# A change to a kernel

A Trainium2 kernel in raw Bass. Each change is traced through the code before it is run; then its result is given, and at the end why.

## The inputs

From the reference program:

~~~python
D_MODEL = 1024
BATCH = 1
SEQ = 1024
DEPTH = 1
DEC_BATCH = 8
DEC_SEQ = 1
PAST_LEN = 512
PAGE_SIZE = 128
D_MIX = D_MODEL
D_GROUP = D_MIX // 4
HEAD_DIM = D_GROUP // 4
H_FOX = D_GROUP // HEAD_DIM
H_NSA = D_GROUP // HEAD_DIM
G_NSA = 2
H_MEM = D_GROUP // HEAD_DIM
D_FOX = H_FOX * HEAD_DIM
D_NSA = H_NSA * HEAD_DIM
D_POOL = D_GROUP
D_MEMX = H_MEM * HEAD_DIM
KV_NSA = G_NSA * HEAD_DIM
POOL_WINDOWS = (2, 4, 8, 16)
N_POOL_GROUPS = len(POOL_WINDOWS)
POOL_GW = D_POOL // N_POOL_GROUPS
POOL_BUF = max(POOL_WINDOWS) - 1
N_MEM = 256
NSA_BLOCK = 64
NSA_TOPN = 16
NSA_WINDOW = 512
NSA_CMP_HID = 256
Q_BLOCK = 128
FGT_BIAS_MEAN = 3.0
RMS_EPS = 1e-6
NEG_INF = -1e30
FORCE_SCORE = 1e4
D_IN = 3 * D_FOX + H_FOX + D_NSA + 6 * KV_NSA + 3 * H_NSA + D_POOL + D_MEMX + D_MIX
kernel_name = "hymba_fox_nsa_pool_decoder_step"
F32 = jnp.float32
_drawn_inputs = setup_inputs
def setup_inputs(seed: int = 0) -> dict:
    key = jax.random.key(seed)
    k = jax.random.split(key, 24)
    n_pages = PAST_LEN // PAGE_SIZE
    n_used = DEC_BATCH * n_pages
    n_phys = n_used + max(1, n_used // 4)
    w_buf = min(NSA_WINDOW, PAST_LEN)
    def nrm(kk, shape, s=1.0):
        return s * jax.random.normal(kk, shape, F32)
    return {
        "x_prompt": nrm(k[0], (BATCH, SEQ, D_MODEL)),
        "x_sample": nrm(k[1], (DEC_BATCH, DEC_SEQ, D_MODEL)),
        "cache_fox_kv": nrm(k[2], (DEPTH, n_phys, PAGE_SIZE, 2, H_FOX, HEAD_DIM)),
        "cache_fox_lf": jax.nn.log_sigmoid(FGT_BIAS_MEAN + nrm(k[3], (DEPTH, n_phys, PAGE_SIZE, H_FOX))),
        "cache_nsa_kv": nrm(k[4], (DEPTH, n_phys, PAGE_SIZE, 4, G_NSA, HEAD_DIM)),
        "state_nsa_win": nrm(k[5], (DEPTH, DEC_BATCH, w_buf, 2, G_NSA, HEAD_DIM)),
        "state_pool": nrm(k[6], (DEPTH, DEC_BATCH, POOL_BUF, D_POOL)),
        "cache_mem_kv": nrm(k[7], (DEPTH, DEC_BATCH, N_MEM, 2, H_MEM, HEAD_DIM)),
        "page_table": jax.random.permutation(k[8], n_phys)[:n_used].reshape(DEC_BATCH, n_pages).astype(jnp.int32),
        "mem_prompt": nrm(k[9], (BATCH, N_MEM, D_MODEL)),
        "norm_g": 1.0 + nrm(k[10], (DEPTH, D_MODEL), 0.05),
        "w_in": nrm(k[11], (DEPTH, D_MODEL, D_IN), D_MODEL ** -0.5),
        "b_fgt": FGT_BIAS_MEAN + nrm(k[12], (DEPTH, H_FOX), 0.5),
        "nsa_pe": nrm(k[13], (DEPTH, 2, NSA_BLOCK, HEAD_DIM), 0.1),
        "nsa_w1": nrm(k[14], (DEPTH, 2, NSA_BLOCK * HEAD_DIM, NSA_CMP_HID), (NSA_BLOCK * HEAD_DIM) ** -0.5),
        "nsa_w2": nrm(k[15], (DEPTH, 2, NSA_CMP_HID, HEAD_DIM), (NSA_CMP_HID / 2.0) ** -0.5),
        "pool_w": nrm(k[16], (DEPTH, N_POOL_GROUPS, POOL_GW, POOL_GW), POOL_GW ** -0.5),
        "pool_scale": 1.0 + nrm(k[17], (DEPTH, D_POOL), 0.1),
        "w_mem_kv": nrm(k[18], (DEPTH, D_MODEL, 2 * D_MEMX), D_MODEL ** -0.5),
        "w_out": nrm(k[19], (DEPTH, D_MIX, D_MODEL), D_MIX ** -0.5),
        "final_g": 1.0 + nrm(k[20], (D_MODEL,), 0.05),
    }
def setup_inputs(seed=0):
    import zlib
    import numpy as np
    out = dict(_drawn_inputs(seed))
    spreads = {}
    factors = {'cache_fox_lf': 4.847, 'nsa_pe': 4.883}
    for name, (base, spread) in spreads.items():
        noise = np.random.default_rng([zlib.crc32(name.encode()), seed]).standard_normal(out[name].shape)
        drawn = base * np.exp(spread * noise) if base else spread * noise
        out[name] = jnp.asarray(drawn.astype(out[name].dtype))
    for name, factor in factors.items():
        out[name] = (out[name] * factor).astype(out[name].dtype)
    return out
~~~

## The kernel

This version passes the check below. Parts that the changes do not touch are left out, as marked.

~~~python
from contextlib import ExitStack
import concourse.bass as bass
from concourse import mybir
F32 = mybir.dt.float32
F32R = mybir.dt.float32r
BF16 = mybir.dt.bfloat16
I32 = mybir.dt.int32
ALU = mybir.AluOpType
ACT = mybir.ActivationFunctionType
AX = mybir.AxisListType
P = 128
D = 1024
KC = D // P
T = 1024
NB = 8
TT = T + NB
NQ = T // P
H = 4
DH = 64
SCALE = DH ** -0.5
NEG = -1e30
EPS = 1e-6
PAST = 512
NPG = PAST // P
NMEM = 256
WIN_T = 512 // P
CH = TT // 3
BLK = 64
NCB = T // BLK
SCB = PAST // BLK
SLOPES = [2.0 ** (-8.0 * (h + 1) / H) for h in range(H)]
POOLW = (2, 4, 8, 16)
R_PROMPT = 2 * NCB
R_ALL = R_PROMPT + 2 * NB * SCB
NJ = BLK // 2
C_FOXQ, C_FOXK, C_FOXV, C_F = 0, 256, 512, 768
C_NSAQ, C_NSAKV, C_G, C_POOL, C_MEMQ, C_Z = 772, 1028, 1796, 1808, 2064, 2320
TILES = [("memk", 0, 0), ("memk", 1, 128), ("memv", 0, 256), ("memv", 1, 384),
# ... lines 39 to 47 left out
AT = {(w, j): m for m, (w, j, _) in enumerate(TILES)}
DVE_TAKES = [sum(1 for w, _, _ in TILES[:m] if w not in ("z", "gate")) for m in range(NT + 1)]
VSI = {("foxv", 0): 0, ("foxv", 1): 1, ("kc", 0): 2, ("vc", 0): 3, ("vs", 0): 4, ("vw", 0): 5,
       ("pool", 0): 6, ("pool", 1): 7}
KNI = {"foxk": 0, "ks": 4, "kw": 6}
QNI = {"foxq": 0, "nsaq": 4, "memq": 8}
# ... lines 54 to 60 stand in the diff
           for h in range(H) for i in order[i2:i2 + 2]]
    both = [u for a, b in zip(sel, win) for u in (a, b)]
    return mem, fox, both
MEM_U, FOX_U, NSA_U = attention_units()
UNITS = MEM_U + FOX_U + NSA_U
# ... lines 66 to 84 left out
         ("pool_map", 0), ("project", 24), ("sample_new", 0), ("project", 25), ("pool_map", 1), ("sample_keys", 0),
         ("sample_values", 0), ("mix", 0)]
# ... lines 87 to 98 stand in the diff
    return g // 2
def build(nc, x_p, x_s, c_fox, c_lf, c_nsa, st_win, st_pool, c_mem, ptab, mem_p, norm_g, w_in, b_f, pe_, w1,
# ... lines 101 to 103 left out
    with ExitStack() as ctx:
        def sb(name, shape, dt=F32):
            return ctx.enter_context(nc.sbuf_tensor(name, shape, dt))
        def sem(name):
            return ctx.enter_context(nc.semaphore(name))
# ... lines 109 to 114 left out
        AUG = sb("AUG", [P, 8, TT])
        XT = sb("XT", [P, TT])
        NAT = sb("NAT", [P, NQ * 512])
        VW = sb("VW", [P, NQ * P])
        KW = sb("KW", [P, 4 * P])
        PP = sb("PP", [P, 4 * 1024])
        OB = sb("OB", [P, 4096 + NJ * (R_ALL + 1)])
        ident = sb("ident", [P, P])
# ... lines 123 to 130 left out
        stat = sb("stat", [P, 64])
# ... lines 132 to 164 left out
        woh = HH[:, 0:KC * D].rearrange("p (k t) -> p k t", k=KC)
        wol = HL[:, 0:KC * D].rearrange("p (k t) -> p k t", k=KC)
        mth, mtl = hh[:, :, T - NMEM:T], hl[:, :, T - NMEM:T]
        TH = WH[:, :, :, :].rearrange("p s k c -> p (s k c)")
        TL = WL[:, :, :, :].rearrange("p s k c -> p (s k c)")
        nat = NAT[:, :].rearrange("p (t c) -> p t c", t=NQ)
# ... lines 171 to 176 stand in the diff
        gbc = OB[:, 6144:7168]
        def pair_slot(q):
            if q < 16:
                where = PP[:, q * 256:(q + 1) * 256]
            elif 20 <= q < 28:
                where = NAT[:, (q - 20) * 512 + 256:(q - 19) * 512]
            else:
                where = VW[:, q % 4 * 256:(q % 4 + 1) * 256]
            return where.rearrange("p (a c) -> p a c", a=2)
        w1s = PP[:, :].rearrange("p (s j e) -> p s j e", s=2, j=8)
        HS = KW[:, 0:2 * R_ALL].rearrange("p (a r) -> p a r", a=2)
        PS = ctx.enter_context(nc.psum_tensor("PS", [P, 8, 512], F32))
        def bk(i):
            return PS[:, i, :]
        def flat(b0, blocks):
            if blocks <= 4:
                return bk(b0)[:, 0:blocks * P]
            return PS[:, b0:b0 + 2, :].rearrange("p a c -> p (a c)")[:, 0:blocks * P]
        G2 = NAT[:, 0:2048].rearrange("p (s c) -> p s c", s=2)
# ... lines 196 to 234 left out
        s_eva = sem("s_eva")
# ... lines 236 to 240 left out
        s_S = sem("s_S")
        s_nm = sem("s_nm")
        s_P = sem("s_P")
        s_pT = sem("s_pT")
# ... lines 245 to 250 stand in the diff
        s_pb = sem("s_pb")
        s_v = sem("s_v")
# ... lines 253 to 256 left out
        s_aug = sem("s_aug")
# ... lines 258 to 280 left out
        s_g = sem("s_g")
# ... lines 282 to 322 left out
        X = OB[:, OT0:OT0 + PAST + 1]
# ... lines 324 to 337 left out
        def _(pe):
            mm, tr = nc.tensor.matmul, nc.tensor.transpose
# ... lines 340 to 371 left out
            def project(m):
# ... lines 373 to 375 left out
                if m >= 2:
                    pe.wait_ge(s_eva, m - 1)
# ... lines 378 to 398 left out
            def taken(m):
                pe.wait_ge(s_eva, m + 1)
                pe.wait_ge(s_evd, DVE_TAKES[m + 1])
            def natural(m):
                what = TILES[m][0]
                taken(m)
                halves = {"memk": ((0,), (1,)), "memv": ((0,), (1,)), "kw": ((4, 5), (6, 7))}.get(
                    what, (range(4), range(4, 8)))
# ... lines 407 to 414 stand in the diff
                        else:
                            last = tr(out[:, n * P:(n + 1) * P], XT[:, t * P:(t + 1) * P], ident[:, :])
# ... lines 417 to 429 stand in the diff
                slot = {"fox": 4 + h, "sel": 4 + h // 2, "win": 6 + h // 2}[what]
                masks = {nk - 1: m_diag}
# ... lines 432 to 442 left out
            def transpose_p(u):
                nk = UNITS[u][4]
                pe.wait_ge(s_P, u + 1)
# ... lines 446 to 453 left out
            def weigh_v(u):
                what, h, i, k0, nk = UNITS[u]
                if even(G0[u + 1]):
                    pe.wait_ge(s_cD, even(G0[u + 1]))
                if odd(G0[u + 1]):
# ... lines 459 to 472 stand in the diff
                         "win": vw[:, t, (h // 2) * DH:(h // 2 + 1) * DH]}[what]
                    last = mm(bk(6 + u % 2)[:, 0:DH],
                              PP[:, 2048 + prob_slot(u) + b * P:2048 + prob_slot(u) + (b + 1) * P], v,
                              start=(b == 0), stop=(b == nk - 1))
                last.then_inc(s_pv, 1)
# ... lines 478 to 484 stand in the diff
                    transpose_p(u)
                    if u > u0:
                        weigh_v(u - 1)
                    if u + n < u1:
                        scores(u + n)
                weigh_v(u1 - 1)
                pe.wait_ge(s_on, u1)
                if even(G0[u1]):
                    pe.wait_ge(s_cD, even(G0[u1]))
                if odd(G0[u1]):
                    pe.wait_ge(s_cA, odd(G0[u1]))
# ... lines 496 to 505 left out
            def compress(kind):
                out = job_d()
                tr(out[:, 0:NJ], pes[:, kind, :], ident[64:96, 64:96]).then_inc(s_TD, 1)
# ... lines 509 to 552 left out
            def forget_t():
                pe.wait_ge(s_lf, 1)
                for half in range(2):
                    out = job_d()
                    for t in range(4):
# ... lines 558 to 564 stand in the diff
                for i in range(NQ):
                    for h in range(H):
                        last = mm(out[:, (4 * i + h) * NCB:(4 * i + h + 1) * NCB],
                                  AUG[0:DH + 2, h, i * P:(i + 1) * P], KCa[:, h // 2, :], start=True, stop=True)
# ... lines 569 to 585 left out
            def pool_last(j):
                taken(21 + j)
                out = job_d()
                tr(out[0:15, 0:P], PP[:, j * 1056 + T:j * 1056 + T + 15], ident[:, :]).then_inc(s_TD, 1)
# ... lines 590 to 666 left out
            def sample_values():
# ... lines 668 to 676 left out
                tr(out[0:NB * SCB, P:P + 32], XC[0:32, 16:16 + NB * SCB], ident[0:32, 0:32]).then_inc(s_TD, 1)
# ... lines 678 to 706 left out
            def values_new():
# ... lines 708 to 710 left out
                mm(PS[32:64, 6, 0:P], PTc[:, :], VCs[:, :], start=False, stop=True)
                mm(PS[64:96, 6, 0:P], PTn[:, 64:96], VNEW[:, 5 * P:6 * P], start=True, stop=True).then_inc(s_vn, 1)
            def values_turn():
                pe.wait_ge(s_vt, 1)
                mm(bk(7)[0:DH, 0:96], OACC[:, :], SELM[:, :], start=True, stop=True).then_inc(s_vo, 1)
# ... lines 716 to 722 stand in the diff
            def mix():
                jobs_taken()
# ... lines 725 to 727 left out
                pe.wait_ge(s_wol, KC)
# ... lines 729 to 747 left out
            for step, n in STEPS:
                if step == "item":
                    if n == 0:
                        pe.wait_ge(s_pc, 1)
# ... lines 752 to 762 left out
                elif step == "attend":
                    if n == 0:
                        taken(6)
# ... lines 766 to 772 stand in the diff
                        attend(len(MEM_U) + len(FOX_U), len(UNITS))
                elif step == "gates":
# ... lines 775 to 802 left out
        def _(act):
            act1 = nc.scalar.activation
            nA, own = [0], [0]
            def link(ins):
                own[0] += 1
                ins.then_inc(s_a, 1)
                act.wait_ge(s_a, own[0])
# ... lines 810 to 815 left out
            def copy(out, in_, scale=None):
                if scale is None:
                    return act1(out, in_, ACT.Copy)
                return act1(out, in_, ACT.Copy, scale=scale)
            def square(i):
# ... lines 821 to 823 left out
                if j == 0:
                    act.wait_ge(s_pc, 1)
# ... lines 826 to 830 left out
            def hi(i):
# ... lines 832 to 834 left out
                dst = mth[:, :, i * P:(i + 1) * P] if i < 2 else hh[:, :, (i - 2) * P:(i - 2) * P + rows]
                copy(dst, src).then_inc(s_hi, 1)
            def take(m):
# ... lines 838 to 841 left out
                news = PS[0:DH, 3 * s + 2, CH - NB:CH]
                cut = lambda ap: ap.rearrange("p (c t) -> p c t", c=3)
                if what == "gate":
                    act.wait_ge(s_TD, mark["natural", 3][1])
                    copy(cut(XT[0:16, :]), PS[0:16, 3 * s:3 * s + 3, 0:CH]).then_inc(s_eva, 1)
# ... lines 847 to 853 stand in the diff
                        act.wait_ge(s_TD, 3)
# ... lines 855 to 861 stand in the diff
                    copy(cut(AUG[0:DH, slot, :]), src).then_inc(s_eva, 1)
                else:
                    copy(VS[0:DH, VSI[what, j], :], news)
                    if what == "pool":
                        copy(cut(PP[0:DH, j * 1056 + 15:j * 1056 + 15 + TT]), src).then_inc(s_eva, 1)
                    else:
                        xt_free(act, m)
                        copy(cut(XT[0:DH, :]), src).then_inc(s_eva, 1)
            def take_chunk(m, c):
# ... lines 871 to 874 left out
                act1(AUG[:, TILES[m][1], c * CH:(c + 1) * CH], bk(1 + c)[:, 0:CH],
                     ACT.Silu).then_inc(s_eva if c == 2 else s_zt, 1)
            def natural(m):
                what, j, _ = TILES[m]
                out = job()
                nat_free(act, m)
# ... lines 881 to 888 stand in the diff
                        if u >= n:
# ... lines 890 to 899 stand in the diff
                            act1(PP[:, c:c + nk * P], flat(score_bank(u), nk), ACT.Exp, bias=stat[:, k:k + 1],
                                 accum_out=stat[:, 16 + k:17 + k]).then_inc(s_P, 1)
                    v = u - n + 1
                    if v >= u0:
                        for g in range(G0[v], G0[v + 1]):
                            if g % 2:
                                act.wait_ge(s_pT, g + 1)
                                if v >= n:
                                    act.wait_ge(s_pv, v - n + 1)
                                c = 4 * (g - G0[v])
# ... lines 910 to 915 stand in the diff
            const(bfb[:, :], b_f.partition_broadcast(P))
            const(pes[:, :, :], pe_[0].rearrange("k (j r) d -> j k (r d)", r=2))
# ... lines 918 to 922 left out
            for step, n in STEPS:
# ... lines 924 to 938 left out
                elif step == "gates":
                    act.wait_ge(s_fgv, 1)
                    act1(fga[:, :, 0:H], fga[:, :, 0:H], ACT.Exp, scale=-1.0)
                    act1(fga[:, :, H:16], FG[:, :, H:16], ACT.Exp, scale=-1.0).then_inc(s_fga, 1)
                    act.wait_ge(s_fga, 1)
                    act1(fga[:, :, 0:H], fga[:, :, 0:H], ACT.Ln, bias=1.0).then_inc(s_fga, 1)
                elif step == "compress":
                    act.wait_ge(s_eva, AT["vc" if n else "kc", 0] + 1)
# ... lines 947 to 962 left out
                elif step == "cmp_scores":
                    act.wait_ge(s_cmv, 1)
                    act1(PP[:, 0:512], PP[:, 0:512], ACT.Exp).then_inc(s_cma, 1)
# ... lines 966 to 997 left out
                elif step == "sample_values":
# ... lines 999 to 1009 left out
                    for j in range(KC):
                        act.wait_ge(s_wo[j % 4], 16 * (j // 4 + 1))
                        copy(woh[:, :, j * P:(j + 1) * P], wo_raw(j)).then_inc(s_woh, 1)
                elif step == "mix":
                    def hi_part(t):
                        cols = NB if t == NQ else P
                        act.wait_ge(s_g, t + 1)
                        if t >= 2:
                            act.wait_ge(s_y, t - 1)
                        gg = G2[:, t % 2, :].rearrange("p (k c) -> p k c", k=KC)[:, :, 0:cols]
                        hv = TH[:, (t % 2) * 1024:(t % 2 + 1) * 1024].rearrange("p (k c) -> p k c", k=KC)[:, :, 0:cols]
                        copy(hv, gg).then_inc(s_gh, 1)
# ... lines 1022 to 1035 left out
        def _(dve):
            v = nc.vector
            nD, own = [0], [0]
            def link(ins):
                own[0] += 1
                ins.then_inc(s_v, 1)
                dve.wait_ge(s_v, own[0])
# ... lines 1043 to 1048 left out
            def normalise(i):
# ... lines 1050 to 1058 left out
                v.scalar_tensor_tensor(out=xn[0:rows, j % 2, :], in0=xr[0:rows, i % 4, :],
                                       scalar=rms[0:rows, 16 + j:17 + j], in1=gbc[0:rows, :],
                                       op0=ALU.mult, op1=ALU.mult).then_inc(s_xn, 1)
# ... lines 1062 to 1071 left out
            def take(m):
# ... lines 1073 to 1076 left out
                dve.wait_ge(s_proj, m + 1)
                src = PS[DH:P, 3 * s:3 * s + 3, 0:CH]
# ... lines 1079 to 1085 stand in the diff
                        dve.wait_ge(s_TD, 3)
# ... lines 1087 to 1093 stand in the diff
                    last = v.tensor_copy(cut(AUG[0:DH, slot, :]), src)
                else:
# ... lines 1096 to 1105 left out
            def natural(m):
# ... lines 1107 to 1109 left out
                n = {"memk": 1, "memv": 1, "kw": 2}.get(what, 4)
                dst, c = nat_place(what, j)
                done(v.tensor_copy(dst[:, n:2 * n, c:c + P], out[:, 0:n * P].rearrange("p (t c) -> p t c", c=P)))
            def negmax(u):
# ... lines 1114 to 1136 stand in the diff
                link(v.reciprocal(r, stat[:, 16 + u % 8:17 + u % 8]))
                if what == "fox":
                    v.tensor_scalar(dst, src, r, None, ALU.mult).then_inc(s_on, 1)
                else:
                    g = H + 3 * h + (1 if what == "sel" else 2)
# ... lines 1142 to 1152 stand in the diff
                            if u >= n:
                                dve.wait_ge(s_pv, u - n + 1)
                            c = 4 * (g - G0[u])
                            blocks = min(4, UNITS[u][4] - c)
                            o = 2048 + prob_slot(u) + c * P
                            v.tensor_copy(PP[:, o:o + blocks * P], bk(4)[:, 0:blocks * P]).then_inc(s_cD, 1)
# ... lines 1159 to 1163 left out
            def pool_mean(j):
                dve.wait_ge(s_eva, 22 + j)
# ... lines 1166 to 1187 left out
            for step, n in STEPS:
# ... lines 1189 to 1205 left out
                elif step == "gates":
                    dve.wait_ge(s_pc, 2)
# ... lines 1208 to 1223 left out
                    v.scalar_tensor_tensor(out=fga[:, :, 0:H], in0=lf[:, :, :], scalar=-1.0, in1=lf[:, :, :],
                                           op0=ALU.mult, op1=ALU.max).then_inc(s_fgv, 1)
# ... lines 1226 to 1229 left out
                    v.reciprocal(fga[:, :, H:16], fga[:, :, H:16]).then_inc(s_gate, 1)
                    dve.wait_ge(s_gate, 1)
                elif step == "forget":
                    for half in range(2):
                        out = job()
                        ini = 0.0 if half == 0 else OB[0:H, 511:512]
                        v.tensor_tensor_scan(OB[0:H, half * 512:(half + 1) * 512], onesc[0:H, 0:1].to_broadcast([H, 512]),
                                             out[0:H, :], ini, ALU.mult, ALU.add).then_inc(s_fD, 1)
                        dve.wait_ge(s_fD, nD[0])
                    v.tensor_scalar(OB[0:H, 1024:2048], OB[0:H, 0:1024], -1.0, None, ALU.mult).then_inc(s_c, 1)
# ... lines 1240 to 1347 left out
                elif step == "sample_values":
# ... lines 1349 to 1367 left out
                    v.tensor_reduce(XC[0:32, 4:5], XC[0:32, 8:16], AX.X, ALU.max, negate=True).then_inc(s_sx, 1)
# ... lines 1369 to 1376 left out
                    v.tensor_tensor(XC[0:32, 16:80].rearrange("p (b n) -> p b n", b=NB),
                                    E8[0:32, :].unsqueeze(2).to_broadcast([32, NB, SCB]),
                                    XC[0:32, 8:16].unsqueeze(1).to_broadcast([32, NB, SCB]), ALU.mult).then_inc(s_px, 1)
# ... lines 1380 to 1393 left out
                elif step == "mix":
                    def sample_pair(p):
                        dve.wait_ge(s_vr, 8 * (p + 1))
                        tmp = VTMP.rearrange("p (q d) -> p q d", d=DH)
                        v.tensor_tensor(tmp, bk(6 + p % 2).rearrange("p (q d) -> p q d", d=DH),
                                        MASK[:, 2 * p:2 * p + 2, :].rearrange("p b h -> p (b h)").unsqueeze(2)
                                        .to_broadcast([P, 8, DH]), ALU.mult).then_inc(s_ve, 1)
# ... lines 1401 to 1422 left out
                    def gate(t):
                        cols = NB if t == NQ else P
                        gg = G2[:, t % 2, :].rearrange("p (k c) -> p k c", k=KC)[:, :, 0:cols]
                        sz = AUG[:, :, t * P:t * P + cols]
                        if t >= 2:
                            dve.wait_ge(s_gh, t - 1)
                        if t == NQ:
                            sample_outputs()
                            v.tensor_tensor(gg, oTs[:, :, :], sz, ALU.mult).then_inc(s_g, 1)
# ... lines 1432 to 1438 stand in the diff
                        part = lambda x_: x_[:, (t % 2) * 1024:(t % 2 + 1) * 1024].rearrange(
                            "p (k c) -> p k c", k=KC)[:, :, 0:cols]
                        v.tensor_tensor(part(TL), gg, part(TH).bitcast(F32), ALU.subtract).then_inc(s_gl, 1)
                    def final(t):
# ... lines 1443 to 1448 left out
                        v.scalar_tensor_tensor(out=y1, in0=y1, scalar=rms[0:rows, 16 + t:17 + t], in1=gf[0:rows, :],
                                               op0=ALU.mult, op1=ALU.mult).then_inc(s_yo, 1)
# ... lines 1451 to 1473 left out
        def _(pool):
            g = nc.gpsimd
            own = [0]
            def link(ins):
                own[0] += 1
                ins.then_inc(s_pb, 1)
                pool.wait_ge(s_pb, own[0])
            link(g.memset(ident[:, :], 0.0))
            link(g.affine_select(out=ident[:, :], in_=ident[:, :], compare_op=ALU.not_equal, fill=1.0, base=0,
                                 pattern=[[-1, P]], channel_multiplier=1))
            g.memset(epsc[:, :], EPS)
            g.memset(onesc[:, :], 1.0).then_inc(s_pc, 1)
            ones = onesc[:, 0:1].unsqueeze(2).to_broadcast([P, KC, P])
            def split(s, landed, hi_, lo_, count):
                pool.wait_ge(s_w[s], landed)
                g.tensor_tensor(hi_, WR[:, s, :, :], ones, ALU.mult).then_inc(s_wcp, 1)
# ... lines 1490 to 1497 left out
            pool.wait_ge(s_pc, 1)
# ... lines 1499 to 1506 left out
            g.iota(BC[:, :], pattern=[[BLK, SCB]], base=BLK - 1 - PAST, channel_multiplier=0,
                   allow_small_or_imprecise_dtypes=True)
            g.iota(rcnt[:, :, :], pattern=[[0, 2], [1, 16]], base=1, channel_multiplier=0,
                   allow_small_or_imprecise_dtypes=True)
# ... lines 1511 to 1513 left out
            link(g.affine_select(out=m_diag[:, :], in_=m_diag[:, :], compare_op=ALU.is_ge, fill=NEG, base=0,
                                 pattern=[[-1, P]], channel_multiplier=1))
            link(g.memset(m_win[:, :], 0.0))
            link(g.affine_select(out=m_win[:, :], in_=m_win[:, :], compare_op=ALU.is_ge, fill=NEG, base=0,
                                 pattern=[[1, P]], channel_multiplier=-1))
            link(g.memset(m_cmp[:, :, :], 0.0))
            link(g.affine_select(out=m_cmp[:, :, :], in_=m_cmp[:, :, :], compare_op=ALU.is_ge, fill=NEG,
                                 base=-(BLK - 1), pattern=[[P, NQ], [-BLK, NCB]], channel_multiplier=1))
            link(g.memset(seen0[:, :], 1.0))
            link(g.affine_select(out=seen0[:, :], in_=seen0[:, :], compare_op=ALU.is_ge, fill=0.0,
                                 base=-(BLK - 1), pattern=[[-BLK, NCB]], channel_multiplier=1))
            for br in range(4):
                r = slice(32 * br, 32 * br + 32)
                link(g.memset(E8[r, :], 1.0))
                link(g.affine_select(out=E8[r, :], in_=E8[r, :], compare_op=ALU.is_ge, fill=0.0, base=0,
# ... lines 1529 to 1544 stand in the diff
            pool.wait_ge(s_pc, 3)
            with pool.Fori(4, NT // 2) as it:
# ... lines 1547 to 1550 left out
        def _(sp):
# ... lines 1552 to 1561 left out
            def load_w(m):
                if m >= 2:
                    sp.wait_ge(s_split, m - 1)
                if m == AT["gate", 0]:
                    for dst, c, sem_ in ((slice(0, H), C_F, s_w[m % 2]), (slice(H, 16), C_G, s_wg)):
                        sp.dma_start(WR[:, m % 2, :, dst],
                                     win[:, c:c + dst.stop - dst.start].rearrange("(k p) c -> p k c", p=P)).then_inc(sem_, 16)
# ... lines 1569 to 1574 left out
            def load_pair(q):
                kind, n, half = q // 16, (q % 16) // 2, q % 2
                if q == 0:
                    sp.wait_ge(s_on, PHASE[0][1])
# ... lines 1579 to 1583 left out
                for a in range(2):
                    pg = page(NPG * n + 2 * half + a)
                    for g in range(2):
                        src = c_nsa[0, bass.ds(pg, 1), :, kind, g, :].rearrange("o (j r) d -> (o j) r d", r=2)
                        dst = pair_slot(q)[a * DH:(a + 1) * DH, g, :].rearrange("p (r d) -> p r d", r=2)
                        sp.dma_start(dst, src).then_inc(s_pair[n], 16)
# ... lines 1590 to 1595 left out
            def store_nat(dst, what):
                sp.dma_start(dst, what).then_inc(s_nst, 16)
# ... lines 1598 to 1613 left out
            sp.wait_ge(s_pt, 16)
            jobs_done("natural", 3)
# ... lines 1616 to 1621 stand in the diff
            sp.dma_start(o_lf[0, 0].rearrange("(t p) h -> p t h", p=P), lf[:, 0:NQ, :]).then_inc(s_st, 16)
# ... lines 1623 to 1629 stand in the diff
                load_w(10 + n)
                if n < 4:
# ... lines 1632 to 1634 left out
            store_nat(o_foxkv[0, 0].rearrange("(t p) a h d -> p t (a h d)", p=P), nat)
            load_w(15)
            load_w(16)
            for q in range(16, 20):
# ... lines 1639 to 1645 stand in the diff
                load_pair(q)
            load_w(17)
# ... lines 1648 to 1671 left out
            sp.wait_ge(s_on, len(UNITS))
# ... lines 1673 to 1687 left out
            def load_kv(b, br, kv, pn, slots):
                if br in (0, 1):
                    for pg in range(NPG):
                        if br == 0:
                            dst = slots[0][:, pg * 256:(pg + 1) * 256]
                            src = c_fox[0, bass.ds(pn[pg], 1), :, kv, :, :].rearrange("o t h d -> (o t) (h d)")
                        else:
                            dst = slots[1][:, pg * P:(pg + 1) * P]
                            src = c_nsa[0, bass.ds(pn[pg], 1), :, 2 + kv, :, :].rearrange("o t g d -> (o t) (g d)")
                        sp.dma_start(dst, src).then_inc(s_kv[br], 16)
# ... lines 1698 to 1714 left out
            for dst, c in ((GC[32:64, 0:1], 1), (GC[64:96, 0:1], 2), (GC[0:32, 1:2], 0)):
                sp.dma_start(dst, fga[0:NB, NQ, H + c:16:3]).then_inc(s_sd, 16)
# ... lines 1717 to 1820 left out
~~~

## The check

Each version is built for the chip and then run in the instruction-level simulator with its race detector on. The run must end, and the outputs must be finite and agree with the reference within bounds. A version can fail by a data race, a semaphore race, a deadlock, NaN or inf, wrong values, a read of memory that it has not written, or a refusal by the build. The simulator fills memory that was never written with NaN and refuses most reads of bytes that still belong to an earlier tile. The race detector takes semaphore waits and drains, with what follows from them, as order. Queue order serves between TensorE's matmuls and transposes, except in the row-tile case below; on another engine it does not order a compute instruction's write after an earlier compute instruction's read, whatever the distance. It also counts as data races, when nothing orders them, two engines on one PSUM bank and 32-partition quadrant, reads included; two matmuls from different row tiles of one tiling mode into one bank and quadrant; and two Pool instructions in which different Q7 cores both read or both write the same 16 partitions, the cores being counted from each operand's start partition. A wait on an engine's compute instruction covers its earlier compute instructions. Most reads of SBUF or PSUM bytes last written under another tensor's name are refused, padding included.

## Change 1, to the kernel above

~~~diff
--- before.py
+++ after.py
@@ -54,7 +54,7 @@
 O_SLOT = [0, 2, 3, 1]
 def attention_units():
     order = [7, 0, 6, 1, 5, 2, 4, 3]
-    mem = [("mem", hp, i, 0, 2 * NMEM // P) for i in range(NQ) for hp in range(H // 2)]
+    mem = [("mem", hp, i2, 0, 4 * NMEM // P) for i2 in range(NQ // 2) for hp in range(H // 2)]
     fox = [("fox", h, i, 0, i + 1) for i in order for h in range(H)]
     sel = [("sel", h, i, 0, i + 1) for i2 in range(0, NQ, 2) for h in range(H) for i in order[i2:i2 + 2]]
     win = [("win", h, i, max(0, i - WIN_T), min(i, WIN_T) + 1) for i2 in range(0, NQ, 2)
@@ -87,12 +87,11 @@
 PHASE = [(0, len(MEM_U)), (len(MEM_U), len(MEM_U) + len(FOX_U)), (len(MEM_U) + len(FOX_U), len(UNITS))]
 ZK = AT["z", 3]
 KEY_JOBS = [[range(10 * i + a, 10 * i + b) for a, b in ((0, 4), (4, 7), (7, 10))] for i in range(4)]
-def ahead(u):
-    return 4 if UNITS[u][0] == "mem" else 2
+AHEAD = 2
 def score_bank(u):
-    return u % 4 if ahead(u) == 4 else 2 * (u % 2)
+    return 2 * (u % 2)
 def prob_slot(u):
-    return u % 4 * 512 if ahead(u) == 4 else u % 2 * 1024
+    return u % 2 * 1024
 def even(g):
     return (g + 1) // 2
 def odd(g):
@@ -171,6 +170,9 @@
         vw = VW[:, :].rearrange("p (t c) -> p t c", t=NQ)
         kw = KW[:, :].rearrange("p (t c) -> p t c", t=4)
         o_nat = OB[:, 0:8192].rearrange("p (g t c) -> p g t c", g=4, t=NQ)
+        oTm = OB[:, 2048:4096].rearrange("p (j t) -> p j t", j=2)
+        RB = KW[:, 0:512].rearrange("p (s c) -> p s c", s=2)
+        RT = VW[:, 0:512].rearrange("p (s c) -> p s c", s=2)
         FT = OB[:, 4096:4096 + NJ * (R_ALL + 1)].rearrange("p (j r) -> p j r", j=NJ)
         xr = OB[:, 0:4096].rearrange("p (s c) -> p s c", s=4)
         xn = OB[:, 4096:6144].rearrange("p (s c) -> p s c", s=2)
@@ -245,6 +247,8 @@
         s_cD = sem("s_cD")
         s_cA = sem("s_cA")
         s_pv = sem("s_pv")
+        s_rb = sem("s_rb")
+        s_rt = sem("s_rt")
         s_on = sem("s_on")
         s_cst = sem("s_cst")
         s_pc = sem("s_pc")
@@ -407,8 +411,10 @@
                 for side, tiles in enumerate(halves):
                     out = job_a() if side == 0 else job_d()
                     for n, t in enumerate(tiles):
-                        if what in ("memk", "foxk", "ks", "kw"):
-                            slot = 4 + {"memk": 2 * TILES[m][1], "foxk": 2 * TILES[m][1], "ks": 0, "kw": 2}[what]
+                        if what == "memk":
+                            last = tr(out[:, n * P:(n + 1) * P], AUG[:, 6 + TILES[m][1], t * P:(t + 1) * P], ident[:, :])
+                        elif what in ("foxk", "ks", "kw"):
+                            slot = 4 + {"foxk": 2 * TILES[m][1], "ks": 0, "kw": 2}[what]
                             for a in range(2):
                                 last = tr(out[:, n * P + a * DH:n * P + a * DH + DH],
                                           AUG[0:DH, slot + a, t * P:(t + 1) * P], ident[0:DH, 0:DH])
@@ -417,13 +423,16 @@
                     last.then_inc(s_TA if side == 0 else s_TD, 1)
             def scores(u):
                 what, h, i, k0, nk = UNITS[u]
-                if u >= ahead(u):
-                    pe.wait_ge(s_P, u - ahead(u) + 1)
+                if u >= AHEAD:
+                    pe.wait_ge(s_P, u - AHEAD + 1)
                 s0 = score_bank(u)
                 if what == "mem":
-                    for e in range(2):
-                        last = mm(bk(s0)[:, e * NMEM:(e + 1) * NMEM], AUG[0:DH, 2 * h + e, i * P:(i + 1) * P],
-                                  AUG[0:DH, 4 + 2 * h + e, 0:NMEM], start=True, stop=True)
+                    for a in range(2):
+                        for e in range(2):
+                            r = slice(e * DH, (e + 1) * DH)
+                            last = mm(bk(s0 + e)[:, a * NMEM:(a + 1) * NMEM],
+                                      AUG[r, 2 + h, (2 * i + a) * P:(2 * i + a + 1) * P], AUG[r, 6 + h, 0:NMEM],
+                                      start=True, stop=True)
                     last.then_inc(s_S, 1)
                     return
                 rows = DH + 2
@@ -459,14 +468,20 @@
                     pe.wait_ge(s_cA, odd(G0[u + 1]))
                 if u >= 2:
                     pe.wait_ge(s_on, u - 1)
+                if what == "mem":
+                    for t in range(2):
+                        for e in range(2):
+                            o = 2048 + prob_slot(u) + 512 * e
+                            mm(bk(6 + u % 2)[e * DH:(e + 1) * DH, 0:2 * P],
+                               nat[:, t, 256 + (2 * h + e) * DH:256 + (2 * h + e + 1) * DH],
+                               PP[:, o:o + 512].rearrange("p (a t c) -> p t a c", a=2, t=2)[:, t],
+                               start=(t == 0), stop=(t == 1))
+                    pe.wait_ge(s_rb, u + 1)
+                    for a in range(2):
+                        last = tr(bk(6 + u % 2)[:, (2 + a) * P:(3 + a) * P], RB[:, u % 2, a * P:(a + 1) * P], ident[:, :])
+                    last.then_inc(s_pv, 1)
+                    return
                 for b in range(nk):
-                    if what == "mem":
-                        e, t = b // 2, b % 2
-                        last = mm(bk(6 + u % 2)[:, e * DH:(e + 1) * DH],
-                                  PP[:, 2048 + prob_slot(u) + b * P:2048 + prob_slot(u) + (b + 1) * P],
-                                  nat[:, t, 256 + (2 * h + e) * DH:256 + (2 * h + e + 1) * DH],
-                                  start=(t == 0), stop=(t == 1))
-                        continue
                     t = k0 + b
                     v = {"fox": nat[:, t, 256 + h * DH:256 + (h + 1) * DH],
                          "sel": nat[:, t, 384 + (h // 2) * DH:384 + (h // 2 + 1) * DH],
@@ -478,7 +493,7 @@
             def attend(u0, u1):
                 pe.wait_ge(s_fA, nA[0])
                 pe.wait_ge(s_fD, nD[0])
-                n = ahead(u0)
+                n = AHEAD
                 for u in range(u0, u0 + n):
                     scores(u)
                 for u in range(u0, u1):
@@ -558,7 +573,7 @@
                         last = tr(out[0:H, t * P:(t + 1) * P], lf[:, 4 * half + t, :], ident[:, :])
                     last.then_inc(s_TD, 1)
             def cmp_scores():
-                pe.wait_ge(s_aug, 48)
+                pe.wait_ge(s_aug, 128)
                 jobs_taken()
                 taken(16)
                 out = job_d()
@@ -716,7 +731,7 @@
             def turn(t):
                 if t:
                     pe.wait_ge(s_g, t)
-                for c in range(KC):
+                for c in range(6):
                     last = tr(bk(4 + c // 4)[:, (c % 4) * P:(c % 4 + 1) * P],
                               o_nat[:, O_SLOT[c // 2], t, (c % 2) * P:(c % 2 + 1) * P], ident[:, :])
                 last.then_inc(s_oT, 1)
@@ -766,7 +781,7 @@
                         attend(0, len(MEM_U))
                     elif n == 1:
                         taken(12)
-                        pe.wait_ge(s_aug, 32)
+                        pe.wait_ge(s_aug, 64)
                         attend(len(MEM_U), len(MEM_U) + len(FOX_U))
                     else:
                         taken(20)
@@ -847,7 +862,7 @@
                 elif what == "z":
                     act1(cut(AUG[:, j, :]), PS[:, 3 * s:3 * s + 3, 0:CH], ACT.Silu).then_inc(s_eva, 1)
                 elif what == "memk":
-                    copy(AUG[0:DH, 4 + 2 * j, 0:NMEM], bk(4 + s)[0:DH, 0:NMEM]).then_inc(s_eva, 1)
+                    copy(AUG[0:DH, 6 + j, 0:NMEM], bk(4 + s)[0:DH, 0:NMEM]).then_inc(s_eva, 1)
                 elif what == "memv":
                     if j:
                         act.wait_ge(s_TA, 3)
@@ -855,7 +870,7 @@
                     copy(XT[0:DH, 0:NMEM], bk(4 + s)[0:DH, 0:NMEM]).then_inc(s_eva, 1)
                 elif what in QNI:
                     copy(QNs[:, QNI[what] + 2 * j, :], news, SCALE)
-                    copy(cut(AUG[0:DH, 2 * j, :]), src, SCALE).then_inc(s_eva, 1)
+                    copy(cut(AUG[0:DH, 2 + j if what == "memq" else 2 * j, :]), src, SCALE).then_inc(s_eva, 1)
                 elif what in KNI:
                     slot = {"foxk": 4 + 2 * j, "ks": 4, "kw": 6}[what]
                     copy(KNs[:, KNI[what] + 2 * j, :], news)
@@ -881,8 +896,11 @@
                 n = {"memk": 1, "memv": 1, "kw": 2}.get(what, 4)
                 dst, c = nat_place(what, j)
                 copy(dst[:, 0:n, c:c + P], out[:, 0:n * P].rearrange("p (t c) -> p t c", c=P)).then_inc(s_fA, 1)
+            def turned(u):
+                act.wait_ge(s_pv, u + 1)
+                copy(RT[:, u % 2, :], bk(6 + u % 2)[:, 2 * P:4 * P]).then_inc(s_rt, 1)
             def attend(u0, u1):
-                n = ahead(u0)
+                n = AHEAD
                 for u in range(u0, u1 + n - 1):
                     if u < u1:
                         act.wait_ge(s_nm, u + 1)
@@ -890,10 +908,10 @@
                             act.wait_ge(s_pT, G0[u - n + 1])
                         c, nk, k = prob_slot(u), UNITS[u][4], u % 8
                         if UNITS[u][0] == "mem":
-                            for e in range(2):
-                                k = 2 * (u % 8) + e
+                            for e in range(4):
+                                k = 4 * (u % 4) + e
                                 last = act1(PP[:, c + e * NMEM:c + (e + 1) * NMEM],
-                                            bk(score_bank(u))[:, e * NMEM:(e + 1) * NMEM], ACT.Exp,
+                                            flat(score_bank(u), 8)[:, e * NMEM:(e + 1) * NMEM], ACT.Exp,
                                             bias=stat[:, k:k + 1], accum_out=stat[:, 16 + k:17 + k])
                             last.then_inc(s_P, 1)
                         else:
@@ -910,6 +928,10 @@
                                 blocks = min(4, UNITS[v][4] - c)
                                 o = 2048 + prob_slot(v) + c * P
                                 copy(PP[:, o:o + blocks * P], bk(5)[:, 0:blocks * P]).then_inc(s_cA, 1)
+                        if UNITS[v][0] == "mem" and v > u0:
+                            turned(v - 1)
+                if UNITS[u0][0] == "mem":
+                    turned(u1 - 1)
             def const(dst, src):
                 act.dma_start(dst, src).then_inc(s_cst, 16)
             act.dma_start(gbc, norm_g.partition_broadcast(P)).then_inc(s_gb, 16)
@@ -1079,7 +1101,7 @@
                 news = PS[DH:P, 3 * s + 2, CH - NB:CH]
                 cut = lambda ap: ap.rearrange("p (c t) -> p c t", c=3)
                 if what == "memk":
-                    last = v.tensor_copy(AUG[0:DH, 5 + 2 * j, 0:NMEM], bk(4 + s)[DH:P, 0:NMEM])
+                    last = v.tensor_copy(AUG[DH:P, 6 + j, 0:NMEM], bk(4 + s)[DH:P, 0:NMEM])
                 elif what == "memv":
                     if j:
                         dve.wait_ge(s_TA, 3)
@@ -1087,7 +1109,8 @@
                     last = v.tensor_copy(XT[DH:P, 0:NMEM], bk(4 + s)[DH:P, 0:NMEM])
                 elif what in QNI:
                     v.tensor_scalar(QNs[:, QNI[what] + 2 * j + 1, :], news, SCALE, None, ALU.mult)
-                    last = v.tensor_scalar(cut(AUG[0:DH, 2 * j + 1, :]), src, SCALE, None, ALU.mult)
+                    dst = AUG[DH:P, 2 + j, :] if what == "memq" else AUG[0:DH, 2 * j + 1, :]
+                    last = v.tensor_scalar(cut(dst), src, SCALE, None, ALU.mult)
                 elif what in KNI:
                     slot = {"foxk": 5 + 2 * j, "ks": 5, "kw": 7}[what]
                     v.tensor_copy(KNs[:, KNI[what] + 2 * j + 1, :], news)
@@ -1114,23 +1137,20 @@
                 nk = UNITS[u][4]
                 dve.wait_ge(s_S, u + 1)
                 if UNITS[u][0] == "mem":
-                    k = 2 * (u % 8)
-                    v.tensor_reduce(stat[:, k:k + 2], bk(score_bank(u)).rearrange("p (e c) -> p e c", e=2), AX.X,
+                    k = 4 * (u % 4)
+                    v.tensor_reduce(stat[:, k:k + 4], flat(score_bank(u), 8).rearrange("p (e c) -> p e c", e=4), AX.X,
                                     ALU.max, negate=True).then_inc(s_nm, 1)
                     return
                 v.tensor_reduce(stat[:, u % 8:u % 8 + 1], flat(score_bank(u), nk), AX.X, ALU.max,
                                 negate=True).then_inc(s_nm, 1)
             def norm(u):
                 what, h, i, _, _ = UNITS[u]
+                if what == "mem":
+                    dve.wait_ge(s_rt, u + 1)
+                    v.tensor_tensor(oTm[:, h, 2 * i * P:2 * (i + 1) * P], bk(6 + u % 2)[:, 0:2 * P], RT[:, u % 2, :],
+                                    ALU.mult).then_inc(s_on, 1)
+                    return
                 dve.wait_ge(s_pv, u + 1)
-                if what == "mem":
-                    k = 2 * (u % 8)
-                    r = stat[:, 32 + k:34 + k]
-                    link(v.reciprocal(r, stat[:, 16 + k:18 + k]))
-                    v.tensor_tensor(o_nat[:, 1, i, h * P:(h + 1) * P].rearrange("p (e d) -> p e d", e=2),
-                                    bk(6 + u % 2)[:, 0:P].rearrange("p (e d) -> p e d", e=2),
-                                    r.unsqueeze(2).to_broadcast([P, 2, DH]), ALU.mult).then_inc(s_on, 1)
-                    return
                 dst = o_nat[:, {"fox": 0, "sel": 2, "win": 2}[what], i, h * DH:(h + 1) * DH]
                 src = bk(6 + u % 2)[:, 0:DH]
                 r, c = stat[:, 32 + u % 8:33 + u % 8], stat[:, 48 + u % 8:49 + u % 8]
@@ -1142,11 +1162,22 @@
                     link(v.tensor_tensor(c, r, fga[:, i, g:g + 1], ALU.mult))
                     v.scalar_tensor_tensor(out=dst, in0=src, scalar=c, in1=dst, op0=ALU.mult,
                                            op1=ALU.add).then_inc(s_on, 1)
+            def spread_sums(u):
+                k = 4 * (u % 4)
+                r = stat[:, 32 + k:36 + k]
+                dve.wait_ge(s_P, u + 1)
+                if u >= 2:
+                    dve.wait_ge(s_pv, u - 1)
+                link(v.reciprocal(r, stat[:, 16 + k:20 + k]))
+                v.tensor_copy(RB[:, u % 2, :].rearrange("p (a e d) -> p e a d", a=2, e=2),
+                              r.rearrange("p (e a) -> p e a", e=2).unsqueeze(3).to_broadcast([P, 2, 2, DH])).then_inc(s_rb, 1)
             def attend(u0, u1):
-                n = ahead(u0)
+                n = AHEAD
                 for u in range(u0, u0 + n):
                     negmax(u)
                 for u in range(u0, u1):
+                    if UNITS[u][0] == "mem":
+                        spread_sums(u)
                     for g in range(G0[u], G0[u + 1]):
                         if g % 2 == 0:
                             dve.wait_ge(s_pT, g + 1)
@@ -1432,7 +1463,9 @@
                         else:
                             dve.wait_ge(s_oT, t + 1)
                             src = PS[:, 4:6, :].rearrange("p a (k c) -> p (a k) c", k=4)
-                            v.tensor_tensor(gg, src, sz, ALU.mult).then_inc(s_g, 1)
+                            v.tensor_tensor(gg[:, 0:6, :], src[:, 0:6, :], sz[:, 0:6, :], ALU.mult)
+                            v.tensor_tensor(gg[:, 6:8, :], oTm[:, :, t * P:(t + 1) * P], sz[:, 6:8, :],
+                                            ALU.mult).then_inc(s_g, 1)
                         dve.wait_ge(s_gh, t + 1)
                         if t >= 2:
                             dve.wait_ge(s_y, t - 1)
@@ -1529,16 +1562,15 @@
                                      pattern=[[-H, NB]], channel_multiplier=1))
                 link(g.affine_select(out=E8[r, :], in_=E8[r, :], compare_op=ALU.is_ge, fill=0.0, base=H - 1,
                                      pattern=[[H, NB]], channel_multiplier=-1))
-            g.memset(AUG[DH:DH + 2, :, :], 1.0).then_inc(s_pc, 1)
+            link(g.memset(AUG[DH:DH + 2, 0:2, :], 1.0))
+            g.memset(AUG[DH:DH + 2, 4:6, :], 1.0).then_inc(s_pc, 1)
             pool.wait_ge(s_pc, 2)
-            link(g.iota(AUG[96:98, 0:4, :], pattern=[[0, 4], [1, TT]], base=0, channel_multiplier=0,
-                        allow_small_or_imprecise_dtypes=True))
-            for h in range(H):
-                link(g.tensor_scalar(AUG[96:98, h, :], AUG[96:98, h, :], -SLOPES[h], None, ALU.mult))
-                link(g.memset(AUG[96:97, h, :], SLOPES[h]))
-            link(g.memset(AUG[96:98, 4:8, :], 1.0))
-            link(g.iota(AUG[96:97, 4:8, :], pattern=[[0, 4], [1, TT]], base=0, channel_multiplier=0,
-                        allow_small_or_imprecise_dtypes=True))
+            for c in (0, 4):
+                link(g.iota(AUG[96:100, c:c + 2, :], pattern=[[0, 2], [1, TT]], base=0, channel_multiplier=0,
+                            allow_small_or_imprecise_dtypes=True))
+            for h, c in enumerate((0, 1, 4, 5)):
+                link(g.tensor_scalar(AUG[96:98, c, :], AUG[96:98, c, :], -SLOPES[h], None, ALU.mult))
+                link(g.memset(AUG[96:97, c, :], SLOPES[h]))
             link(g.memset(KCa[DH:DH + 2, :, :], 1.0))
             g.iota(KCa[DH:DH + 1, :, :], pattern=[[0, 2], [BLK, NCB]], base=BLK - 1, channel_multiplier=0,
                    allow_small_or_imprecise_dtypes=True).then_inc(s_pc, 1)
@@ -1616,6 +1648,10 @@
             store_nat(o_memkv[0, 0].rearrange("(t p) a h d -> p t (a h d)", p=P), nat[:, 0:2, :])
             load_w(7)
             load_w(8)
+            sp.wait_ge(s_on, PHASE[0][1])
+            sp.wait_ge(s_pc, 2)
+            sp.dma_start(AUG[64:66, 2:4, :], AUG[64:66, 0:2, :]).then_inc(s_aug, 16)
+            sp.dma_start(AUG[64:66, 6:8, :], AUG[64:66, 4:6, :]).then_inc(s_aug, 16)
             for q in range(4):
                 load_pair(q)
             sp.wait_ge(s_lf, 1)
@@ -1623,7 +1659,7 @@
             sp.dma_start(o_lf_s[0, :, 0, :], lf[0:NB, NQ, :]).then_inc(s_st, 16)
             load_w(9)
             sp.wait_ge(s_c, 1)
-            sp.wait_ge(s_pc, 2)
+            sp.wait_ge(s_aug, 32)
             sp.dma_start(AUG[65:66, 0:4, 0:T], OB[0:H, 0:1024]).then_inc(s_aug, 16)
             sp.dma_start(AUG[64:65, 4:8, 0:T], OB[0:H, 1024:2048]).then_inc(s_aug, 16)
             for n in range(5):
@@ -1639,7 +1675,10 @@
                 load_pair(q)
             sp.wait_ge(s_on, PHASE[1][1])
             sp.wait_ge(s_pc, 3)
-            sp.dma_start(AUG[64:66, :, :], AUG[96:98, :, :]).then_inc(s_aug, 16)
+            for c in (0, 4):
+                sp.dma_start(AUG[64:66, c // 2:c // 2 + 2, :], AUG[96:98, c:c + 2, :]).then_inc(s_aug, 16)
+            for c in (0, 4):
+                sp.dma_start(AUG[64:65, 4 + c // 2:6 + c // 2, :], AUG[98:99, c:c + 2, :]).then_inc(s_aug, 16)
             load_w1(0)
             load_w1(1)
             for q in range(20, 23):
~~~

### Trace

1. Hunks in order.
- `mem` units: 8 instead of 16, each a pair of query tiles, 8 blocks.
- `AHEAD = 2` replaces `ahead`: mem score banks are 0/1 and 2/3, prob slots 0/1024.
- New views: `oTm` (OB 2048:4096), `RB` (KW 0:512), `RT` (VW 0:512). New semaphores `s_rb`, `s_rt`.
- `natural("memk")` transposes AUG slot 6+j over 128 partitions.
- `scores`, `weigh_v` for mem: row-packed keys, transposed output, plus two transposes of `RB`.
- `s_aug` thresholds 48→128 and 32→64. `turn` does 6 columns.
- Takes: memk goes to slots 6/7, memq to slots 2/3, both halves.
- ACT: `turned`, four Exps. DVE: `negmax`, `norm`, `spread_sums`, split `gate`.
- Pool: ones only in slots 0:2 and 4:6, iota rows 96:100. SP: two copies after mem, four before NSA.

2. Do the score matmuls collide? For e=0 the operands are partitions 0:64 and the output is `bk(s0)`; for e=1 they are 64:128 and the output is `bk(s0 + 1)`. The row tiles differ, but the banks differ too (u=0: 0 and 1; u=1: 2 and 3). u=2 returns to 0/1 with the same row tile per bank, after `s_P >= 1`, which follows exp(0). The a=0 and a=1 matmuls write disjoint columns, each with start and stop, so a cleared bit harms nothing. Fox unit 8 takes banks 0/1 after `s_P >= 7`, so unit 6 has been read.

3. Does the block order agree end to end? Bank s0+e, column a*256 makes chunk 2e+a of `flat(..., 8)`. Exp puts it at c+(2e+a)*256, so its blocks are 4e+2a+t. `weigh_v` reads o=2048+slot+512e as `(a t c)` and picks t, giving [P,2,128] against an output of [64,256]. Sizes match at 256 columns. The highest PP column is 2048+1024+1024=4096, the tensor's end. Max, sum and reciprocal indices are all 2e+a. The printed lines settle no rule about equal rank of `mm` operands, a small build risk.

4. PV accumulation in bank 6+u%2: with t outer, e=0 writes partitions 0:64 and e=1 writes 64:128. By the Trainium skill's PSUM page, `first_mm` clears the bank only on the quadrants written, so e=1's start leaves e=0's bits alone. The RB transposes to columns 256:512 may clear bits, but both sums are complete then. All six have K=128, so no row tile differs. Both halves close.

5. Reciprocal layout: RB[token, a, e, d]=r[2e+a]; transposed tile a gives partition e*64+d, column token. PV output is partition e*64+d, columns (a, token), and RT has the same arrangement. The product lands in `oTm[:, h, 256i:256i+256]`. `norm` has one PSUM input and one SBUF input, which is legal. The spread copy uses a partition dim plus three, and also fits.

6. Could the RB, RT or stat reuse race? RB[u%2] is rewritten after `s_pv >= u-1`, whose last increment follows the transposes of unit u-2. RT[u%2] is rewritten after `s_pv >= u+1`; `weigh_v(u)` had waited `s_on >= u-1`, so norm(u-2) has read it. stat slot 4*(u%4): exp(4) overwrites the sums of unit 0 after `s_nm >= 5`, and negmax(4) follows the linked reciprocal(0). The r slot at reciprocal(4) was last read by the spread copy of unit 0; spread_sums(2) waited `s_pv >= 1`, which sits behind `s_rb >= 1`. Fox's stat writes at u=8 come after norm(7). Nothing is left open here.

7. Is there a cycle? u=0: PE issues scores 0 and 1; DVE negmax 0 and 1; ACT exp(0); DVE spread_sums(0); PE transposes unit 0. ACT at u=1: exp(1), odd copy of unit 0, no `turned`. PE transpose_p(1), then weigh_v(0) with `s_rb >= 1`, then scores(2). ACT at u=2 needs `s_nm >= 3`, then does the odd copy of unit 1 and `turned(0)`. The tail of DVE's loop (lines 1159 to 1163) is not printed. If it runs norm(u-1) and negmax(u+2) in either order: at DVE u=1, norm(0) needs turned(0) from ACT u=2, which needs negmax(2), issued by DVE at u=0. That is earlier, so it holds. Middle, u=4: norm(3) needs ACT u=5, exp(5) from negmax(5) at DVE u=3. Last: the loop runs to u=8, giving turned(6), then turned(7), then norm(7). `s_rt` reaches 8 and `s_on` reaches 8.

8. Copies and bank 6/7: DVE and ACT copy into the prob-T slot after `s_pv >= u-1`. ACT reads columns 256:512 in `turned` and DVE reads the bank only after `s_rt`, so those readers never overlap. PE returns after `s_on`. Banks 4/5 keep the group parity, two groups per mem unit.

9. Who writes AUG rows 64:66? DVE's memq fills 64:128 of slots 2/3 and memk fills slots 6/7, columns 0:256. Pool now writes only slots 0:2 and 4:6, both rows 64:66 and rows 96:100, so no overlap. SP waits `s_on >= 8` and `s_pc >= 2`, then copies ones into slots 2:4 and 6:8 over all TT columns. Pool's first memset is linked, the second carries s_pc=2. SP waits `s_aug >= 32` before overwriting row 65 of slots 0:4 with c and row 64 of slots 4:8 with -c. PE's fox wait is 64: 32+32. The new SP wait on `s_on` stands just before load_pair(0), which had the same wait, so no new hold arises.

10. NSA rows: c=0,1,4,5 carry heads 0..3, with row 96=slope and row 97=-slope*t. DMAs move [96:98, 0:2] to slots 0:2 and [96:98, 4:6] to 2:4. Row 98 (iota) goes to row 64 of slots 4:6 and 6:8. Row 65 of slots 4:8 remains one, from the memset and the copy. Total 64+4*16=128, matching `cmp_scores`; that full count cannot be met by a partial one. The NSA attend relies on `cmp_scores` before it; the order in STEPS is not fully printed, as it was for 48.

11. Does `oTm` hit live bytes? OB 2048:4096 is group 1 of `o_nat`, exactly where mem output went. `forget` uses 0:2048 and FT starts at 4096. xr reads precede the mem attend. RB and RT lie in KW and VW, whose printed users (kw/vw naturals, HS, pairs from q=16) come later, behind `s_on >= 8` or PE handshakes.

12. Mix: `turn` covers c=0..5, with slots 0, 2, 3. `gate` multiplies src[:, 0:6] and takes 6:8 from `oTm`; only the second increments `s_g`, and a wait on it covers the first. The sample tile still uses oTs over all 8.

13. Weighing: layouts, counts and slot reuse all agree. The riskiest new access is the ones copy into AUG rows 64:66 of slots 2:4, which memq occupied; `sp.wait_ge(s_on, PHASE[0][1])` closes it, and `sp.wait_ge(s_aug, 32)` orders what follows. Remaining doubt lies in unprinted lines and the 3-D matmul operand. The forecast is a pass.

Verdict before the run: it passes the check (chance of passing: 80 in 100).

### Result

The version passed the check. It also gave the right result on a Trainium2 chip.

## Why change 1 passed

A near version failed with a data race:

~~~text
PsumBankConflict: PSUM bank conflict (core 0): DVE READ(PS) and the earlier PE WRITE(PS) both use PSUM bank 0, partitions 0-31, and nothing orders them: the earlier instruction is PE instruction #413 and engine DVE is only synchronized with PE instructions through #410.
Prior Instruction I-522 :  PE Matmult out=[dt.float32@PS_set+256:[[4096, 128], [1, 256]]] in=[dt.float32@AUG_set+6192:[[8256, 64], [1, 256]], dt.float32@AUG_set+2192:[[8256, 64], [1, 128]]] start_tensor_calc=True stop_tensor_calc=True tile_size=(64, 128) tile_position=(0, 0) 
[cut]
~~~

From that version to this one (the hunks that bear on the fault; 4 others are left out):

~~~diff
--- before.py
+++ after.py
@@ -88,10 +88,9 @@
 ZK = AT["z", 3]
 KEY_JOBS = [[range(10 * i + a, 10 * i + b) for a, b in ((0, 4), (4, 7), (7, 10))] for i in range(4)]
-def ahead(u):
-    return 4 if UNITS[u][0] == "mem" else 2
+AHEAD = 2
 def score_bank(u):
-    return u % 4 if ahead(u) == 4 else 2 * (u % 2)
+    return 2 * (u % 2)
 def prob_slot(u):
-    return u % 4 * 512 if ahead(u) == 4 else u % 2 * 1024
+    return u % 2 * 1024
 def even(g):
     return (g + 1) // 2
@@ -192,6 +191,4 @@
         def bk(i):
             return PS[:, i, :]
-        def mem_scores(u):
-            return PS[:, 2 * (u % 2):2 * (u % 2) + 2, u % 4 // 2 * NMEM:(u % 4 // 2 + 1) * NMEM]
         def flat(b0, blocks):
             if blocks <= 4:
@@ -427,12 +424,14 @@
             def scores(u):
                 what, h, i, k0, nk = UNITS[u]
-                if u >= ahead(u):
-                    pe.wait_ge(s_P, u - ahead(u) + 1)
+                if u >= AHEAD:
+                    pe.wait_ge(s_P, u - AHEAD + 1)
                 s0 = score_bank(u)
                 if what == "mem":
-                    for e in range(2):
-                        r = slice(e * DH, (e + 1) * DH)
-                        last = mm(mem_scores(u)[:, e, :], AUG[r, 2 + h, i * P:(i + 1) * P],
-                                  AUG[r, 6 + h, 0:NMEM], start=True, stop=True)
+                    for a in range(2):
+                        for e in range(2):
+                            r = slice(e * DH, (e + 1) * DH)
+                            last = mm(bk(s0 + e)[:, a * NMEM:(a + 1) * NMEM],
+                                      AUG[r, 2 + h, (2 * i + a) * P:(2 * i + a + 1) * P], AUG[r, 6 + h, 0:NMEM],
+                                      start=True, stop=True)
                     last.then_inc(s_S, 1)
                     return
@@ -492,5 +494,5 @@
                 pe.wait_ge(s_fA, nA[0])
                 pe.wait_ge(s_fD, nD[0])
-                n = ahead(u0)
+                n = AHEAD
                 for u in range(u0, u0 + n):
                     scores(u)
@@ -897,7 +899,7 @@
             def turned(u):
                 act.wait_ge(s_pv, u + 1)
-                copy(RT[:, u % 2, :], bk(6 + u % 2)[:, P:2 * P]).then_inc(s_rt, 1)
+                copy(RT[:, u % 2, :], bk(6 + u % 2)[:, 2 * P:4 * P]).then_inc(s_rt, 1)
             def attend(u0, u1):
-                n = ahead(u0)
+                n = AHEAD
                 for u in range(u0, u1 + n - 1):
                     if u < u1:
@@ -907,8 +909,8 @@
                         c, nk, k = prob_slot(u), UNITS[u][4], u % 8
                         if UNITS[u][0] == "mem":
-                            for e in range(2):
-                                k = 2 * (u % 8) + e
+                            for e in range(4):
+                                k = 4 * (u % 4) + e
                                 last = act1(PP[:, c + e * NMEM:c + (e + 1) * NMEM],
-                                            mem_scores(u)[:, e, :], ACT.Exp,
+                                            flat(score_bank(u), 8)[:, e * NMEM:(e + 1) * NMEM], ACT.Exp,
                                             bias=stat[:, k:k + 1], accum_out=stat[:, 16 + k:17 + k])
                             last.then_inc(s_P, 1)
@@ -1136,6 +1138,7 @@
                 dve.wait_ge(s_S, u + 1)
                 if UNITS[u][0] == "mem":
-                    k = 2 * (u % 8)
-                    v.tensor_reduce(stat[:, k:k + 2], mem_scores(u), AX.X, ALU.max, negate=True).then_inc(s_nm, 1)
+                    k = 4 * (u % 4)
+                    v.tensor_reduce(stat[:, k:k + 4], flat(score_bank(u), 8).rearrange("p (e c) -> p e c", e=4), AX.X,
+                                    ALU.max, negate=True).then_inc(s_nm, 1)
                     return
                 v.tensor_reduce(stat[:, u % 8:u % 8 + 1], flat(score_bank(u), nk), AX.X, ALU.max,
@@ -1161,14 +1164,14 @@
                                            op1=ALU.add).then_inc(s_on, 1)
             def spread_sums(u):
-                k = 2 * (u % 8)
-                r = stat[:, 32 + k:34 + k]
+                k = 4 * (u % 4)
+                r = stat[:, 32 + k:36 + k]
                 dve.wait_ge(s_P, u + 1)
                 if u >= 2:
                     dve.wait_ge(s_pv, u - 1)
-                link(v.reciprocal(r, stat[:, 16 + k:18 + k]))
-                v.tensor_copy(RB[:, u % 2, :].rearrange("p (e d) -> p e d", e=2),
-                              r.unsqueeze(2).to_broadcast([P, 2, DH])).then_inc(s_rb, 1)
+                link(v.reciprocal(r, stat[:, 16 + k:20 + k]))
+                v.tensor_copy(RB[:, u % 2, :].rearrange("p (a e d) -> p e a d", a=2, e=2),
+                              r.rearrange("p (e a) -> p e a", e=2).unsqueeze(3).to_broadcast([P, 2, 2, DH])).then_inc(s_rb, 1)
             def attend(u0, u1):
-                n = ahead(u0)
+                n = AHEAD
                 for u in range(u0, u0 + n):
                     negmax(u)
~~~

The easiest break is the reuse of the score banks. `scores` for unit u writes `bk(s0 + e)`, banks 0/1 or 2/3 by u%2, so units 0 and 2 share banks. DVE reads them in `negmax`, ACT in the Exp calls.

PE first takes `pe.wait_ge(s_P, u - AHEAD + 1)`. For unit 2 that is `s_P >= 1`, after exp(0). Exp(0) had waited `s_nm >= 1`, so negmax(0) is finished too. With `AHEAD = 2`, run-ahead equals the two-bank-pair rotation.

The near version kept four units ahead while `mem_scores` had only two bank pairs, giving units u and u+2 different column halves. Its write at `PS_set+256`, with AUG offsets 6192 (slot 6) and 2192 (slot 2, column 128), is the e=0 matmul of unit 2. DVE was synchronized through #410, likely the last matmul of unit 0; #413 is then the first of unit 2, and the read likely negmax(0). Disjoint columns do not help. The check and the PSUM page forbid two engines together on one bank and quadrant, reads included; the page says the chip raises `PSUM_COLLISION`. The near version on a chip: not run. The passing version ran correctly there.

The trace in hindsight. The forecast was right. Step 2 decided it: for unit 2 it found the `s_P >= 1` wait, though it left unsaid that DVE's read is covered through `s_nm`. Step 7 is false at "then weigh_v(0) with `s_rb >= 1`, then scores(2)": PE's first `attend` trip issues scores(2) right after transpose_p(0); the unit after weigh_v(0) is scores(3). The absence of a cycle stands. Step 7 also rested on the left-out tail of DVE's loop, step 10 on unprinted STEPS, and step 11 on unprinted guards of KW and VW. The result settles the build doubt about the 3-D `mm` operand and shows no deadlock in this order. Step 13 named the ones copy as the riskiest access; the near run points to the score banks.

To carry over. When a change alters how many score units run ahead or which PSUM banks they use, check that the reuse wait covers every reader of the whole bank and quadrant, since separate column halves do not separate engines.
